# A change to a kernel

A Trainium2 kernel in raw Bass. Each change is traced through the code before it is run; then its result is given, and at the end why.

## The inputs

From the reference program:

~~~python
D_MODEL = 1024
BATCH = 1
SEQ = 256
DEPTH = 2
N_HEADS = 16
HEAD_DIM = D_MODEL // N_HEADS
N_MIXERS = 2
GRID_W = 64
NA_ROWS = 8
NA_COLS = 16
DIL_GROUPS = ((128, 1), (512, 4), (2048, 16))
N_GROUPS = len(DIL_GROUPS)
BAND_BLOCK = 128
D_FF = -(-8 * D_MODEL // (3 * 256)) * 256
RMS_EPS = 1e-6
NEG_INF = -1e30
N_A_LAYERS = (DEPTH + 1) // 2
N_B_LAYERS = DEPTH // 2
MEM_LEN = 256
EPS = 1e-6
N_NORMS = 8
D_FF_2 = 2816
RW_HEADS = 8
RW_HEAD_DIM = 64
RW_WIDTH = RW_HEADS * RW_HEAD_DIM
RW_DECAY_RANK = 64
RW_AAA_RANK = 64
RW_GATE_RANK = 128
RW_LN_EPS = 64e-5
RW_SIZES = (RW_WIDTH, RW_WIDTH, RW_WIDTH, RW_DECAY_RANK, RW_AAA_RANK, RW_GATE_RANK)
RW_IN = 3 * RW_WIDTH + RW_DECAY_RANK + RW_AAA_RANK + RW_GATE_RANK
RT_HEADS = 4
RT_KEY_DIM = 128
RT_VAL_DIM = 128
RT_WIDTH = RT_HEADS * RT_VAL_DIM
RT_CHUNK = 128
RT_ROPE_BASE = 10000.0
RT_SIZES = (RT_HEADS * RT_KEY_DIM, RT_HEADS * RT_KEY_DIM, RT_WIDTH, RT_WIDTH)
RT_IN = 2 * RT_HEADS * RT_KEY_DIM + 2 * RT_WIDTH
def setup_inputs(seed=0):
    out = dict(first_inputs(seed))
    for name, value in second_inputs(seed + 1).items():
        if name != "x":
            out[name + "_2"] = value
    return out
def setup_inputs(seed=0):
    import zlib
    import numpy as np
    out = dict(_drawn_inputs(seed))
    spreads = {}
    factors = {'mem_norm_g_2': 3.376,
     'rw_w2_2': 3.726,
     'rw_a0_2': 3.626,
     'rw_k_k_2': 2.827,
     'rw_ln_g_2': 6.831,
     'rw_ln_b_2': 6.542,
     'rt_gn_g_2': 6.495,
     'rt_gn_b_2': 6.355,
     'dsa_q_norm_g_2': 6.546,
     'dsa_kv_norm_g_2': 8.0,
     'sc_conv_b_2': 55.553}
    for name, (base, spread) in spreads.items():
        noise = np.random.default_rng([zlib.crc32(name.encode()), seed]).standard_normal(out[name].shape)
        drawn = base * np.exp(spread * noise) if base else spread * noise
        out[name] = __import__('jax').numpy.asarray(drawn.astype(out[name].dtype))
    for name, factor in factors.items():
        out[name] = (out[name] * factor).astype(out[name].dtype)
    return out
~~~

## The kernel

This version passes the check below. Parts that the changes do not touch are left out, as marked.

~~~python
from contextlib import ExitStack
import numpy as np
import concourse.bass as bass
from concourse import mybir
P = 128
D = 1024
T = 256
KT = D // P
FF = 2816
FT = FF // P
CHUNK = 2048
HEADS, HD = 16, 64
# ... lines 13 to 49 left out
    two = lambda a: a.reshape(2, P, 512).transpose(1, 0, 2).reshape(P, 1024)
# ... lines 51 to 60 left out
def build_program(nc, stages, wstream, xin, xtok, memin, memtok, vecs_d, gains_d, consts_d, rpb, small, out):
    NCH = n_chunks(stages)
    with ExitStack() as ctx:
# ... lines 64 to 80 left out
        for s_, (kind_, _) in enumerate(stages):
# ... lines 82 to 114 left out
        AR = nc.alloc_sbuf_tensor_at("AR", [P, 2 * FT, T], F32R, offset=ar_at)
# ... lines 116 to 121 left out
        acc = [ctx.enter_context(nc.psum_tensor(f"acc{i}", [P, 512], F32)) for i in range(4)]
        pj = [ctx.enter_context(nc.psum_tensor(f"pj{i}", [P, 512], F32)) for i in range(3)]
        mb = ctx.enter_context(nc.psum_tensor("mb", [P, 512], F32))
# ... lines 125 to 175 left out
        def mm3(o, slot, b, k_hi, k_lo, first, last, inc=None):
# ... lines 177 to 188 left out
        def tile_fm(bank, half, slot, hs=xh, ls=xl, off=0, lofs=0):
# ... lines 190 to 198 left out
        def pair_tm(bank, slot, hs=xh, ls=xl, off=0, lofs=0):
            for t in range(2):
                tt = slice(t * P, (t + 1) * P)
# ... lines 202 to 209 left out
        def link(dve, ins):
            n_v[0] += 1
            ins.then_inc(vchain, 1)
            dve.wait_ge(vchain, n_v[0])
# ... lines 214 to 221 left out
        def act_hi(act, g, gs, it, c):
            if isinstance(g, int) and g + 3 >= NCH:
                return
            act.wait_ge(w_used, g + 1)
            act.wait_ge(w_raw[gs], (it + 2) * 16)
            nc.scalar.activation(whi[:, gs, :], raw[:, gs, :], ACT.Copy).then_inc(w_hi, 1)
        def dve_lo(dve, g, gs):
# ... lines 229 to 231 left out
            nc.vector.tensor_tensor(wlo[:, gs, :], raw[:, gs, :], whi[:, gs, :].bitcast(F32),
                                    ALU.subtract).then_inc(w_lo, 1)
# ... lines 234 to 236 left out
        def first_lo(dve, j):
            dve.wait_ge(w_hi, j + 1)
            nc.vector.tensor_tensor(wlo[:, j, :], raw[:, j, :], whi[:, j, :].bitcast(F32),
                                    ALU.subtract).then_inc(w_lo, 1)
# ... lines 241 to 280 left out
        def bcast_dve(dve, tag, dst, perm=False):
            dve.wait_ge(*at(tag, "bc", 1))
            src = mb[:, 0:T]
# ... lines 284 to 286 left out
        def pre_hi(act, tag, gain, perm, k):
            if tag != "s0pre":
                act.wait_ge(*at(tag, "tr", k + 1))
            src = x_fm(tag, k)
# ... lines 291 to 305 left out
        def pre_lo(dve, tag, gain, perm, k):
# ... lines 307 to 309 left out
            nc.vector.scalar_tensor_tensor(f(xl[:, k, :]), n(x_fm(tag, k)), v(gain, k), f(xh[:, k, :].bitcast(F32)),
                                           ALU.mult, ALU.subtract).then_inc(sg(tag, "lo"), 1)
# ... lines 312 to 373 left out
        def out_pe(pe, w, nk, lo_at, tag, ready, nxt, beside=lambda pe, c: None, fill=keep_busy, kt0=0,
# ... lines 375 to 402 left out
            def body(c, g, gs, it, p, ps):
# ... lines 404 to 407 left out
                for kk in range(2):
                    pe.wait_ge(*at(tag, ready, c * 2 + kk + 1))
                    for b in range(2 if c < early else 0, 4):
                        t, h = divmod(b, 2)
                        tt = slice(t * P, (t + 1) * P)
# ... lines 413 to 545 left out
        def attn_dve(dve, tag, units, u0, finish, after=lambda i: None, busy=(), first=lambda: None):
# ... lines 547 to 581 left out
        def attn_act(act, tag, units, u0, finish, after=lambda i: None):
# ... lines 583 to 590 left out
            def copy_pt(u, U):
                for b, (bank, _, PT) in enumerate(parts(u, U)):
# ... lines 593 to 595 left out
                    nc.scalar.activation(PT, bank[:, 0:U["nk"] // n_parts(U)], ACT.Copy).then_inc(sg(tag, "pts"), 1)
# ... lines 597 to 618 left out
        def split_out(tag, perm, o_bank):
            def dst(a):
                return a if not perm else a.rearrange("p (l r) -> p r l", r=4)
            def src(a):
                return a if not perm else a.rearrange("p (r l) -> p r l", r=4)
            def hi(grp):
                nc.scalar.activation(dst(AR[:, grp, :]), src(o_bank(grp)), ACT.Copy).then_inc(sg(tag, "oh"), 1)
            def lo(dve):
                def f(grp):
                    dve.wait_ge(*at(tag, "oh", grp + 1))
                    nc.vector.tensor_tensor(dst(AR[:, 8 + grp, :]), src(o_bank(grp)),
                                            dst(AR[:, grp, :].bitcast(F32)), ALU.subtract)\
                        .then_inc(sg(tag, "od"), 1)
                return f
            return hi, lo
        def ffn(tag, s, nxt):
# ... lines 635 to 647 left out
            def dve_f(dve, w):
                def body(c, g, gs, it, p, ps):
# ... lines 650 to 661 left out
                    nc.vector.tensor_tensor(AR[:, bass.ds(c + FT, 1), :] if not isinstance(c, int) else AR[:, c + FT, :],
                                            M, (AR[:, bass.ds(c, 1), :] if not isinstance(c, int)
                                                else AR[:, c, :]).bitcast(F32),
                                            ALU.subtract).then_inc(sg(tag, "lo2"), 1)
                chunk_loop(dve, w, FT, body, peel=2, is_proj=True)
                out_dve(dve, w, FT)
            def act_f(act, w):
                def body(c, g, gs, it, p, ps):
# ... lines 670 to 676 left out
                    nc.scalar.activation(AR[:, bass.ds(c, 1), :] if not isinstance(c, int) else AR[:, c, :],
                                         M, ACT.Copy).then_inc(sg(tag, "hi2"), 1)
# ... lines 679 to 731 left out
        def mixer(tag, kind, s, nxt):
# ... lines 733 to 766 left out
            def na_units(ps_):
# ... lines 768 to 770 left out
                for hl, t in ((0, 0), (0, 1), (1, 0), (1, 1)):
                    grp, tt, h = 2 * ps_ + hl, slice(t * P, (t + 1) * P), 4 * ps_ + 2 * hl
# ... lines 773 to 780 left out
            def dil_units(ps_):
# ... lines 782 to 784 left out
                for hl, t in ((0, 0), (0, 1), (1, 0), (1, 1)):
                    grp, b, tt = 2 * ps_ + hl, 3 * hl, slice(t * P, (t + 1) * P)
# ... lines 787 to 796 left out
            def pe_f(pe, w):
# ... lines 798 to 819 left out
                def fill(i):
                    for _ in range(STEPS.get(i, 0)):
# ... lines 822 to 826 left out
                        o, slot = pj[w.p % 3][:, half * T:(half + 1) * T], w.g % 3
                        if c % 3 == 2:
                            wk, tt = slice(k * T, (k + 1) * T), slice(half * P, (half + 1) * P)
# ... lines 830 to 857 left out
            def dve_f(dve, w):
                late = {}
# ... lines 860 to 913 left out
                attn_dve(dve, tag, all_units(0), 0, lo_f(dve), after=behind,
                         busy=[u for u in range(4 * UP) if len(chunks_behind(u))],
                         first=lambda: low_late("first", "whole"))
# ... lines 917 to 937 left out
        def xattn(tag, kind, s, nxt):
            XH = 4
# ... lines 940 to 942 left out
            Q = take(XH, T)
# ... lines 944 to 1039 left out
            def dve_f(dve, w):
                p0 = w.p
                sbank = score_banks(p0)
                def evac(dst, r):
                    dve.wait_ge(w_used, w.g + 1)
                    src = pj[w.p % 3][:, :].rearrange("p (a t) -> p a t", a=2)
# ... lines 1046 to 1075 left out
                def low_part(grp):
                    dve.wait_ge(*A_("oh", 2 * grp + 2))
                    nc.vector.tensor_tensor(pair_of(AR[:, 8:12], grp), mb[:, :], pair_of(AR, grp).bitcast(F32),
                                            ALU.subtract).then_inc(sg(tag, "od"), 2)
# ... lines 1080 to 1102 left out
            def act_f(act, w):
# ... lines 1104 to 1109 left out
                def copied(u):
# ... lines 1111 to 1113 left out
                    nc.scalar.activation(PTb[:, u % 2, :], tbank[u][:, :], ACT.Copy).then_inc(sg(tag, "pts"), 1)
                def high_part(grp):
                    act.wait_ge(*A_("pv", 2 * grp + 2))
                    nc.scalar.activation(pair_of(AR, grp), mb[:, :], ACT.Copy).then_inc(sg(tag, "oh"), 2)
# ... lines 1118 to 1134 left out
        def dsa(tag, kind, s, nxt):
# ... lines 1136 to 1269 left out
            def dve_f(dve, w):
# ... lines 1271 to 1308 left out
                def out_low(k):
                    kt = (k + 4) % 8
                    dve.wait_ge(S("oh"), k + 1 if k < 4 else 8)
                    src = hb[:, kt - 4, :] if kt >= 4 else pj[kt // 2][:, (kt % 2) * T:(kt % 2 + 1) * T]
                    nc.vector.tensor_tensor(AR[:, 8 + kt, :], src, AR[:, kt, :].bitcast(F32), ALU.subtract)\
                        .then_inc(S("rdy"), 1)
# ... lines 1315 to 1381 left out
            def act_f(act, w):
                def copy_q(d, bank):
                    nc.scalar.activation(d.rearrange("p a t -> p (a t)"), bank[:, :], ACT.Copy).then_inc(S("qc"), 1)
# ... lines 1385 to 1422 left out
                for b in range(4):
                    nc.scalar.activation(QL[:, 2 * b:2 * b + 2, :].rearrange("p a t -> p (a t)"), acc[b][:, :],
                                         ACT.Copy).then_inc(S("qlc"), 1)
                def fin(grp):
                    nc.scalar.activation(OL[:, 2 * grp:2 * grp + 2, :].rearrange("p a t -> p (a t)"),
                                         o_pair(grp)[:, :], ACT.Copy).then_inc(sg(tag, "od"), 2)
                def beside_units(i):
                    if i >= 4:
                        k = i - 4
                        act.wait_ge(S("cv"), k + 1)
                        nc.scalar.activation(AR[:, 4 + k, :], hb[:, k, :], ACT.Copy).then_inc(S("oh"), 1)
# ... lines 1434 to 1444 left out
                act.wait_ge(S("rdy"), 8)
# ... lines 1446 to 1451 left out
        def group_norm(dve, Y, n, sq, st, eps):
# ... lines 1453 to 1455 left out
            link(dve, nc.vector.tensor_tensor(Y, Y, st[:, 0:m].unsqueeze(2).to_broadcast([P, m, n]), ALU.subtract))
# ... lines 1457 to 1461 left out
        def rwrt(tag, kind, s, nxt):
            RH, C = 8, 64
            assert FS >= 20800
            def f(at, *shape):
                n = int(np.prod(shape))
                a = F0[:, at:at + n]
                if len(shape) == 2:
                    a = a.rearrange("p (a b) -> p a b", b=shape[1])
                elif len(shape) == 3:
                    a = a.rearrange("p (a b c) -> p a b c", b=shape[1], c=shape[2])
                elif len(shape) == 4:
                    a = a.rearrange("p (a b c d) -> p a b c d", b=shape[1], c=shape[2], d=shape[3])
                return a
# ... lines 1475 to 1481 stand in the diff
            XWG = f(6144, 2, T)
            SCANM = f(6656, T)
            WA2 = f(6912, 512)
            G2 = f(7424, 512)
            AMASK = f(9216, 512)
            LEV = f(9728, 7, C)
# ... lines 1488 to 1494 stand in the diff
            KTt = E2
            E1, KS = L, LD
            T1, T2 = f(10560, 4, T), f(11584, 4, T)
            ZT = [Sb[:, a, :].rearrange("p (u n) -> p u n", n=P) for a in range(2)] + \
                 [PTb[:, a, :].rearrange("p (u n) -> p u n", n=P) for a in range(2)]
            ST = Sb[:, :, :].rearrange("p a (b h n) -> p (a b) h n", b=2, n=C)
# ... lines 1501 to 1503 left out
            q0 = 14656
            RQ, RK = f(0, 4, T), f(1024, 4, T)
            RV = f(2048, 2, 512)
            RG = f(3072, 4, T)
            DEC = f(7936, 4, 512)
            ROC, ROS = f(9984, T), f(10240, T)
# ... lines 1510 to 1516 stand in the diff
            MU1 = sm[:, 0:14]
            SWP = f(10560, P)
            rt_stat = f(0, 32)
# ... lines 1520 to 1526 stand in the diff
            LAM = float(np.exp(-0.5))
            def hrows(h):
                return slice(64 * (h % 2), 64 * (h % 2) + 64)
            def u4(bank):
                return bank[:, 0:4 * C].rearrange("p (a n) -> p a n", n=C)
            halves = (slice(0, 64), slice(64, 128))
            def pe_f(pe, w):
                tt = lambda t: slice(t * P, (t + 1) * P)
                p0 = w.p
                def evacuated(c):
                    pe.wait_ge(pj_free, 3 + p0 + c + 1)
                def swapped(X, banks):
                    for i in range(4):
                        last = nc.tensor.matmul(banks[i // 2][:, (i % 2) * T:(i % 2 + 1) * T], SWP, X[:, i, :],
                                                start=True, stop=True)
                    last.then_inc(Sx("sw"), 1)
                def beside(c):
# ... lines 1544 to 1547 left out
                    elif c == 5:
                        swapped(RQ, (acc[0], acc[1]))
                    elif c == 9:
                        pe.wait_ge(Sx("rot"), 4)
                        for h, bank in enumerate((acc[2], acc[3], acc[0], mb)):
                            for st in range(2):
                                last = nc.tensor.matmul(bank[:, st * T:(st + 1) * T], RK[:, h, tt(st)], RQ[:, h, :],
                                                        start=True, stop=True)
                            last.then_inc(Sx("rs"), 1)
                    elif c == 10:
                        for h in range(4):
                            pe.wait_ge(Sx("rd"), h + 1)
                            for t in range(2):
                                for st in range(t + 1):
                                    last = nc.tensor.matmul(acc[1 + t][:, h * P:(h + 1) * P], STt[:, h, st, tt(t)],
# ... lines 1563 to 1617 left out
                for t in range(2):
                    for i in range(4):
                        last = nc.tensor.transpose(acc[2 + t][:, i * P:(i + 1) * P], V[:, i, tt(t)], ident)
                    last.then_inc(Sx("vt"), 1)
                def turn_retention():
                    pe.wait_ge(Sx("gn"), 1)
                    pe.wait_ge(Sx("ttc"), 2)
                    for h in range(4):
                        for t in range(2):
                            last = nc.tensor.transpose(acc[h // 2][:, (h % 2) * T + t * P:(h % 2) * T + (t + 1) * P],
                                                       O[:, t, h * P:(h + 1) * P], ident)
                    last.then_inc(Sx("rt"), 1)
# ... lines 1630 to 1638 left out
                for x, src in enumerate((BT, KTt)):
                    for t in range(2):
                        bank = (acc[0], acc[1], pj[2], mb)[2 * x + t]
                        for i in range(4):
                            last = nc.tensor.transpose(bank[:, i * P:(i + 1) * P], src[:, i, tt(t)], ident)
                        last.then_inc(Sx("tt"), 1)
# ... lines 1645 to 1671 stand in the diff
                def turned(g):
                    for j in range(4):
                        for rr in halves:
                            last = nc.tensor.matmul(zb[g][rr, j * C:(j + 1) * C], Z[rr, 4 * g + j, :], ident[rr, rr],
# ... lines 1676 to 1680 left out
                for lv in range(1, 6):
                    n = 4 * (lv - 1)
                    for g in range(4):
                        pe.wait_ge(Sx("E"), n + g + 1)
# ... lines 1685 to 1691 stand in the diff
                        pe.wait_ge(Sx("Q"), n + g + 1)
                        if lv == 1:
                            pe.wait_ge(Sx("wyc"), g + 1)
                        else:
# ... lines 1696 to 1702 stand in the diff
                        for g in range(4):
                            pe.wait_ge(Sx("zn"), n + g + 1)
                            turned(g)
                pe.wait_ge(Sx("zn"), 20)
                yb = [pj[0], pj[1], pj[2], mb]
# ... lines 1708 to 1714 stand in the diff
                    for h in range(RH):
                        last = nc.tensor.matmul(yb[2 * t + h % 2][cr, hcol(h)], ART[hrows(h), h // 2, t, 1, cr],
                                                ST[hrows(h), c - 1, h // 2, :], start=first and h < 2, stop=True,
                                                skip_group_check=True)
# ... lines 1719 to 1726 stand in the diff
                    cr = slice(64 * half, 64 * half + 64)
                    if c:
                        pe.wait_ge(Sx("S"), c)
                        for h in range(RH):
                            last = nc.tensor.matmul(acc[h % 2][cr, hcol(h)], ART[hrows(h), h // 2, t, 0, cr],
                                                    ST[hrows(h), c - 1, h // 2, :], start=True, stop=True)
                        last.then_inc(Sx("x"), 1)
                    if c < 3:
                        for h in range(RH):
                            nc.tensor.matmul(acc[3][hrows(h), hcol(h)], TM[cr, 1, t, h * C:(h + 1) * C],
                                             TM[cr, 2, t, h * C:(h + 1) * C], start=h < 2, stop=False,
                                             skip_group_check=True)
                    else:
                        from_state(1, False).then_inc(Sx("y"), 1)
                    if c:
                        pe.wait_ge(Sx("X"), c)
                    for h in range(RH):
                        last = nc.tensor.matmul(acc[2][cr, h * C:(h + 1) * C], Z[cr, 8 * t + h, :],
                                                X1[cr, h * C:(h + 1) * C] if c else W1[cr, 0, h * C:(h + 1) * C],
                                                start=True, stop=True)
                    last.then_inc(Sx("up"), 1)
                    if c > 1:
                        from_state(c, True)
                    pe.wait_ge(Sx("U"), c + 1)
                    if c < 3:
                        for h in range(RH):
                            last = nc.tensor.matmul(acc[3][hrows(h), hcol(h)], TM[cr, 0, t, h * C:(h + 1) * C],
                                                    own(t, h)[cr], start=False, stop=True, skip_group_check=True)
                        last.then_inc(Sx("sp"), 1)
                    if c in (1, 2):
                        from_own(0, range(4 * (c - 1), 4 * c), c == 1)
                from_own(1, range(RH), False).then_inc(Sx("y"), 1)
                def turn_y(pe, c):
                    if c == 1:
                        for t in range(2):
                            pe.wait_ge(Sx("ygn"), t + 1)
                            for i in range(4):
# ... lines 1764 to 1766 left out
                out_pe(pe, w, 8, 8, tag, "rdy", nxt, lambda pe, c: mem_pe(pe, nmt, c), first_keys(w, nmt), 4,
                       inside=turn_y)
            def dve_f(dve, w):
# ... lines 1770 to 1780 left out
                flat = lambda a: a.rearrange("p a t -> p (a t)")
# ... lines 1782 to 1817 left out
                late = []
                for c in range(13):
                    dve.wait_ge(w_used, w.g + 1)
                    bank = pj[w.p % 3]
                    for half in range(2):
                        src = bank[:, half * T:(half + 1) * T]
# ... lines 1824 to 1863 left out
                dve.wait_ge(Sx("rr"), 1)
# ... lines 1865 to 1872 left out
                nc.vector.tensor_tensor(LD, L, LD, ALU.subtract).then_inc(Sx("L"), 1)
# ... lines 1874 to 1888 left out
                nc.vector.scalar_tensor_tensor(BT, A, 0.5, E2, ALU.mult, ALU.mult).then_inc(Sx("tld"), 1)
                nc.vector.tensor_tensor(KTt, K_, E2, ALU.mult).then_inc(Sx("tld"), 1)
                for t in range(2):
                    ts_ = slice(t * P, (t + 1) * P)
                    x = nc.vector.scalar_tensor_tensor(ART[:, :, t, 0, :], KK[:, :, ts_], -1.0, LD[:, :, ts_],
# ... lines 1894 to 1896 left out
                for t in range(2):
                    ts_ = slice(t * P, (t + 1) * P)
                    x = nc.vector.tensor_tensor(ART[:, :, t, 1, :], R[:, :, ts_], E1[:, :, ts_], ALU.mult)
                x.then_inc(Sx("tld"), 1)
                link(dve, nc.vector.tensor_copy(EC, E1.rearrange("p h (c n) -> p h c n", n=C)[:, :, :, C - 1]))
                dve.wait_ge(Sx("bs"), 1)
                for b in range(2):
                    Vb = V[:, 2 * b:2 * b + 2, :]
                    x = nc.vector.tensor_tensor(Vb, Vb, two(pj[b]), ALU.mult)
                x.then_inc(Sx("bvd"), 1)
# ... lines 1907 to 1944 stand in the diff
                    n = 4 * (lv - 1)
                    for g in range(4):
                        us = slice(4 * g, 4 * g + 4)
                        dve.wait_ge(Sx("Zp"), n + g + 1)
                        if lv > 1:
                            dve.wait_ge(Sx("zn"), n - 4 + g + 1)
# ... lines 1951 to 1960 stand in the diff
                    if c:
                        dve.wait_ge(Sx("x"), c)
                        for odd in range(2):
                            hv = lambda a: a.rearrange("p (a b n) -> p a b n", b=2, n=C)[:, :, odd, :]
                            x = nc.vector.tensor_tensor(hv(X1[cr, :]), acc[odd][cr, 0:4 * C].rearrange(
                                "p (a n) -> p a n", n=C), hv(W1[cr, t, :]), ALU.add)
                        x.then_inc(Sx("X"), 1)
                    dve.wait_ge(Sx("up"), c + 1)
                    nc.vector.tensor_copy(Uv(t)[cr], acc[2][cr, :].rearrange("p (a n) -> p a n", n=P))\
                        .then_inc(Sx("U"), 1)
                    if c < 3:
                        dve.wait_ge(Sx("sp"), c + 1)
                        src = acc[3][:, 0:4 * C].rearrange("p (a n) -> p a n", n=C)
                        if c:
                            link(dve, nc.vector.tensor_tensor(ST[:, c, :, :], src, ST[:, c - 1, :, :], ALU.add))
                            src = ST[:, c, :, :]
                        nc.vector.tensor_tensor(ST[:, c, :, :], src, EC[:, :, c:c + 1].to_broadcast([P, 4, C]),
                                                ALU.mult).then_inc(Sx("S"), 1)
                        dve.wait_ge(Sx("S"), c + 1)
                yb = [pj[0], pj[1], pj[2], mb]
                heads = lambda a: a.rearrange("p (h n) -> p h n", n=C)
                spread = lambda a: a.unsqueeze(2).to_broadcast([P, RH, C])
                stat = [[rw_stat[:, 32 * t + 8 * i:32 * t + 8 * i + 8] for i in range(4)] for t in range(2)]
                for t in range(2):
                    dve.wait_ge(Sx("y"), t + 1)
                    for odd in range(2):
                        hv = lambda a: a.rearrange("p (a b n) -> p a b n", b=2, n=C)[:, :, odd, :]
                        x = nc.vector.tensor_tensor(hv(YP[:, t, :]), hv(YP[:, t, :]),
                                                    yb[2 * t + odd][:, 0:4 * C].rearrange("p (a n) -> p a n", n=C), ALU.add)
# ... lines 1990 to 2006 left out
                def low_y(i):
                    dve.wait_ge(Sx("rhi"), 5 + i)
                    nc.vector.tensor_tensor(AR[:, 8 + i, :], YF[:, i, :], AR[:, i, :].bitcast(F32), ALU.subtract)\
                        .then_inc(Sx("rdy"), 1)
# ... lines 2011 to 2025 left out
            def act_f(act, w):
                fl = lambda a: a.rearrange("p a t -> p (a t)")
                p0 = w.p
                late = []
                def beside(c):
                    if c == 10:
# ... lines 2032 to 2035 left out
                        for t in range(2):
                            nc.scalar.activation(O[:, t, :], acc[1 + t][:, :], ACT.Copy).then_inc(Sx("oc"), 1)
                    elif c == 11:
# ... lines 2039 to 2043 left out
                        nc.scalar.activation(fl(OQ), fl(O), ACT.Square).then_inc(Sx("rq"), 1)
                    elif c == 12:
# ... lines 2046 to 2048 left out
                        act.dma_start(AMASK, c_dram("amask")).then_inc(Sx("masks"), 16)
# ... lines 2050 to 2084 left out
                nc.scalar.activation(fl(E2), fl(L), ACT.Exp, scale=-1.0).then_inc(Sx("e"), 1)
                nc.scalar.activation(fl(LD), fl(LD), ACT.Exp).then_inc(Sx("e"), 1)
                act.wait_ge(Sx("e"), 2)
                nc.scalar.activation(fl(E1), fl(L), ACT.Exp).then_inc(Sx("e"), 1)
                act.wait_ge(Sx("lrg"), 1)
                for b in range(2):
                    nc.scalar.activation(fl(G[:, 2 * b:2 * b + 2, :]), acc[b][:, :], ACT.Copy).then_inc(Sx("gc"), 1)
                for t in range(2):
                    act.wait_ge(Sx("vt"), t + 1)
                    nc.scalar.activation(TM[:, 2, t, :], acc[2 + t][:, :], ACT.Copy).then_inc(Sx("vtc"), 1)
                act.wait_ge(pj_free, 3 + p0 + 15)
                act.wait_ge(Sx("bon"), 1)
                nc.scalar.activation(fl(TG), fl(RG), ACT.Tanh).then_inc(Sx("tg"), 1)
                for n in range(4):
                    x, t = divmod(n, 2)
                    act.wait_ge(Sx("tt"), n + 1)
                    nc.scalar.activation(TM[:, x, t, :], (acc[0], acc[1], pj[2], mb)[n][:, :], ACT.Copy)\
                        .then_inc(Sx("ttc"), 1)
                act.wait_ge(Sx("rt"), 1)
                for h in range(4):
                    nc.scalar.activation(O2[:, h // 2, (h % 2) * T:(h % 2 + 1) * T],
                                         acc[h // 2][:, (h % 2) * T:(h % 2 + 1) * T], ACT.Identity,
                                         scale=v("gn_g", h), bias=v("gn_b", h)).then_inc(Sx("yg"), 1)
                zb = [acc[2], acc[3], pj[2], mb]
                def turned(lv):
# ... lines 2110 to 2128 stand in the diff
                for t in range(2):
                    act.wait_ge(Sx("yc"), t + 1)
                    nc.scalar.activation(W1[:, t, :], YP[:, t, :], ACT.Square).then_inc(Sx("yq"), 1)
                act.dma_start(GB, gains_d[s, :, :]).then_inc(sg(f"s{s}post", "g"), 16)
                mem_high(act, nmt, mem_order[0:4])
                act_phase(act, w, 1)
                def high_y(i):
                    act.wait_ge(Sx("yf"), i + 1)
                    nc.scalar.activation(AR[:, i, :], YF[:, i, :], ACT.Copy).then_inc(Sx("rhi"), 1)
# ... lines 2138 to 2145 left out
                act.wait_ge(Sx("rdy"), 8)
                mem_high(act, nmt, mem_order[4:8])
                act_phase(act, w, 1)
            def load(act):
                for dst, src in ((DEC.rearrange("p a n -> p (a n)"), c_dram("decay")), (ROC, c_dram("rot_c")),
                                 (ROS, c_dram("rot_s")), (SCANM, c_dram("scan")), (SWP, c_dram("swap"))):
                    act.dma_start(dst, src).then_inc(Sx("ld"), 16)
                act.dma_start(WA2, small[:, SCOL["wa2"][0]:SCOL["wa2"][0] + 512]).then_inc(Sx("ld"), 16)
                act.dma_start(G2, small[:, SCOL["g2"][0]:SCOL["g2"][0] + 512]).then_inc(Sx("ld"), 16)
            def pool_f(gp):
                gp.wait_ge(Sx("rv"), 1)
                nc.gpsimd.tensor_tensor(rt_stat[:, 24:32], rt_stat[:, 16:24], power[:, 0:1].to_broadcast([P, 8]), ALU.pow)\
                    .then_inc(Sx("rr"), 1)
# ... lines 2159 to 2199 left out
        def _(act):
# ... lines 2201 to 2204 left out
            for i in range(2):
# ... lines 2206 to 2209 left out
                nc.scalar.activation(whi[:, i, :], raw[:, i, :], ACT.Copy).then_inc(w_hi, 1)
# ... lines 2211 to 2213 left out
            nc.scalar.activation(whi[:, 2, :], raw[:, 2, :], ACT.Copy).then_inc(w_hi, 1)
# ... lines 2215 to 2271 left out
def extra_tiles(kind, idx, w):
# ... lines 2273 to 2276 left out
    if kind == "rwrt":
        W = w["ev_w_in_2"][0]
        rt = [1792 + 512 * i + P * h for i in range(4) for h in range(4)]
# ... lines 2280 to 2336 left out
        elif kind in ("na", "dil"):
# ... lines 2338 to 2361 left out
    row = 2 * t[None, :] + p[:, None] // 64
    at = 63 - (p % 64)[:, None, None, None, None] + (4 * ps_[:, None, None, None, None, None] + h[:, None, None]) * 465 \
        + ((7 - row)[:, :, None, None, None] + r[:, None]) * 31 + 15 + c
    return padded[at].reshape(4, P, 2 * 4 * T)
def const_tables():
    f = np.float32
    i = np.arange(P)
    c = {"ident": np.eye(P), "ones": np.ones((P, P)), "blk": (i[:, None] // 64 == i[None] // 64) * 1.0,
         "swap": ((i[:, None] + 64) % P == i[None]) * 1.0,
# ... lines 2371 to 2377 left out
    for t in range(2):
        tq = tok[t * P:(t + 1) * P]
        d = np.abs(tq[:, None] - tok[None])
        own = d[:, t * P:(t + 1) * P]
        same = lambda m: (tq[:, None] - tq[None]) % m == 0
        dist[:, t, :T] = np.where(d <= 64, d, 1e32)
        dist[:, t, T:T + P] = np.where(same(4), own, 1e32)
        dist[:, t, T + P:] = np.where(same(16), own, 1e32)
# ... lines 2386 to 2388 left out
    c["rot_c"] = np.cos(np.concatenate([ang, ang]))
    c["rot_s"] = np.concatenate([-np.sin(ang), np.sin(ang)])
    dec = np.zeros((P, RT_H, 2, T))
    for h in range(RT_H):
        for st in range(2):
# ... lines 2394 to 2403 stand in the diff
    c["causal"] = np.concatenate([np.where(pos[None] <= (t * P + i)[:, None], 0.0, -1e30) for t in range(2)], axis=1)
    return np.concatenate([np.asarray(c[n], f) for n, _ in CONSTS], axis=1)
def small_weights(w):
    s = np.zeros((P, SMALL_N), np.float32)
    for name, a in small_parts(w).items():
        at, n = SCOL[name]
# ... lines 2410 to 2426 left out
~~~

## The check

Each version is built for the chip and then run in the instruction-level simulator with its race detector on. The run must end, and the outputs must be finite and agree with the reference within bounds. A version can fail by a data race, a semaphore race, a deadlock, NaN or inf, wrong values, a read of memory that it has not written, or a refusal by the build. The simulator fills memory that was never written with NaN and refuses most reads of bytes that still belong to an earlier tile.

## Change 1, to the kernel above

~~~diff
--- before.py
+++ after.py
@@ -1475,7 +1475,6 @@
             ART = f(0, 4, 2, 2, P)
             BT = f(2048, 4, T)
             Z = f(2048, 16, C)
-            AD = f(3072, 16, C)
             V = f(4096, 4, T)
             G = f(5120, 4, T)
             TM = f(6144, 3, 2, 512)
@@ -1488,7 +1487,8 @@
             EC = f(10496, 4, 4)
             W1 = f(10560, 2, 512)
             YP = f(11584, 2, 512)
-            AM = f(12608, 16, 4, P)
+            AM = f(12608, 16, 4, C)
+            UO = f(18752, 8, P)
             R, K_, LD, A, KK = (f(12608 + 1024 * i, 4, T) for i in (0, 1, 2, 3, 7))
             L = Sb[:, :, :].rearrange("p a (b t) -> p (a b) t", t=T)
             E2 = PTb[:, :, :].rearrange("p a (b t) -> p (a b) t", t=T)
@@ -1510,7 +1510,7 @@
             STt = f(q0, 4, 2, T)
             O = f(q0 + 2048, 2, 512)
             OQ = f(q0 + 3072, 2, 512)
-            O2 = f(10560, 2, 512)
+            O2 = f(q0 + 3072, 2, 512)
             TG = f(11584, 4, T)
             HW0, HA0 = nt[:, 8:12], nt[:, 12:16]
             KA, KA1 = nt[:, 0:4], nt[:, 4:8]
@@ -1520,7 +1520,7 @@
             SS16, RS16 = f(32, 16), f(48, 16)
             M2 = f(5120, 2, T)
             YF = f(0, 4, T)
-            rw_stat = AM[:, 8, 3, :]
+            rw_stat = f(q0 + 2432, P)
             Sx = lambda n: sem(f"{tag}_{n}")
             nmt = f"s{int(tag[1:]) + 1}m"
             RKs = P ** -0.5
@@ -1645,27 +1645,32 @@
                 pe.wait_ge(Sx("tld"), 4)
                 pe.wait_ge(Sx("vtc"), 2)
                 ub = [acc[2], acc[3], pj[0], pj[1]]
-                for u in range(16):
-                    t, h = divmod(u, 8)
-                    rr = hrows(h)
-                    if u == 2:
+                for pr in range(8):
+                    t, hp = divmod(pr, 4)
+                    if pr == 2:
+                        turn_retention()
                         pe.wait_ge(Sx("bvd"), 1)
-                    elif u == 4:
-                        turn_retention()
-                    if u >= 4:
-                        pe.wait_ge(Sx("am"), u - 3)
-                    ar = ART[rr, h // 2, t, :, :].rearrange("p a n -> p (a n)")
-                    nc.tensor.matmul(ub[u % 4][:, 0:T], BT[rr, h // 2, tt(t)], ar, start=True, stop=True)
-                    last = nc.tensor.matmul(ub[u % 4][:, T:2 * T], KTt[rr, h // 2, tt(t)], ar, start=True, stop=True)
+                    if pr >= 4:
+                        pe.wait_ge(Sx("am"), pr - 3)
+                    for x, src in enumerate((BT, KTt)):
+                        for swap in range(2):
+                            for b in range(2):
+                                rr, cr = halves[b], halves[b ^ swap]
+                                at = slice(t * P + cr.start, t * P + cr.stop)
+                                last = nc.tensor.matmul(ub[pr % 4][cr, b * T + x * P:b * T + (x + 1) * P].rearrange(
+                                    "p (a n) -> p a n", n=C), src[rr, hp, at], ART[rr, hp, t, :, cr],
+                                    start=True, stop=True)
                     last.then_inc(Sx("ap"), 1)
-                pe.wait_ge(Sx("am"), 16)
                 pe.wait_ge(Sx("ttc"), 4)
                 pe.wait_ge(Sx("yg"), 4)
                 for kind_, banks in ((2, (acc[0], acc[1])), (3, (pj[0], pj[1]))):
                     for u in range(16):
                         t, h = divmod(u, 8)
-                        last = nc.tensor.matmul(banks[t][:, h * C:(h + 1) * C], AM[:, u, kind_, :],
-                                                TM[:, 2, t, h * C:(h + 1) * C], start=True, stop=True)
+                        if kind_ == 2 and u % 2 == 0:
+                            pe.wait_ge(Sx("am"), u // 2 + 1)
+                        for rr in halves:
+                            last = nc.tensor.matmul(banks[t][rr, h * C:(h + 1) * C], AM[rr, u, kind_, :],
+                                                    TM[rr, 2, t, h * C:(h + 1) * C], start=True, stop=True)
                     last.then_inc(Sx("wy"), 1)
                 zb = [acc[2], acc[3], pj[2], mb]
                 za = [acc[0], acc[1], pj[0], pj[1]]
@@ -1685,7 +1690,7 @@
                         pe.wait_ge(Sx("zt"), n + g + 1)
                         for j in range(4):
                             for rr in halves:
-                                last = nc.tensor.matmul(zb[g][rr, j * C:(j + 1) * C], AM[rr, 4 * g + j, 2, 0:C],
+                                last = nc.tensor.matmul(zb[g][rr, j * C:(j + 1) * C], AM[rr, 4 * g + j, 2, :],
                                                         ZT[g][rr, j, 0:C], start=True, stop=True)
                         last.then_inc(Sx("Qp"), 1)
                     for g in range(4):
@@ -1696,7 +1701,7 @@
                             pe.wait_ge(Sx("zn"), n - 4 + g + 1)
                         for j in range(4):
                             for rr in halves:
-                                last = nc.tensor.matmul(za[g][rr, j * C:(j + 1) * C], AM[rr, 4 * g + j, 3, 0:C],
+                                last = nc.tensor.matmul(za[g][rr, j * C:(j + 1) * C], AM[rr, 4 * g + j, 3, :],
                                                         Z[rr, 4 * g + j, :], start=True, stop=True)
                         last.then_inc(Sx("Zp"), 1)
                     if lv < 5:
@@ -1708,7 +1713,7 @@
                 def hcol(h):
                     return slice((h // 2) * C, (h // 2 + 1) * C)
                 def own(t, h):
-                    return AM[:, 4 * t + h // 2, 2, (h % 2) * C:(h % 2 + 1) * C]
+                    return UO[:, 4 * t + h // 2, (h % 2) * C:(h % 2 + 1) * C]
                 def from_state(c, first):
                     t, half = divmod(c, 2)
                     cr = slice(64 * half, 64 * half + 64)
@@ -1719,8 +1724,10 @@
                     return last
                 def from_own(t, heads, first):
                     for h in heads:
-                        last = nc.tensor.matmul(yb[2 * t + h % 2][:, hcol(h)], AM[:, 8 * t + h, 1, :], own(t, h),
-                                                start=first and h < 2, stop=True, skip_group_check=True)
+                        for rr in halves:
+                            last = nc.tensor.matmul(yb[2 * t + h % 2][rr, hcol(h)], AM[rr, 8 * t + h, 1, :],
+                                                    own(t, h)[rr], start=first and h < 2, stop=True,
+                                                    skip_group_check=True)
                     return last
                 for c in range(4):
                     t, half = divmod(c, 2)
@@ -1907,38 +1914,36 @@
                 ub = [acc[2], acc[3], pj[0], pj[1]]
                 dve.wait_ge(Sx("tld"), 4)
                 dve.wait_ge(Sx("masks"), 32)
-                for u in range(16):
-                    if u == 8:
-                        dve.wait_ge(Sx("rt"), 1)
-                    dve.wait_ge(Sx("ap"), u + 1)
-                    nc.vector.tensor_tensor(AM[:, u].rearrange("p a n -> p (a n)"), ub[u % 4][:, :], AMASK, ALU.mult)\
-                        .then_inc(Sx("am"), 1)
-                dve.wait_ge(Sx("am"), 16)
-                dve.wait_ge(Sx("tg"), 1)
-                link(dve, nc.vector.scalar_tensor_tensor(flat(TG), flat(TG), 1.0, flat(RG), ALU.add, ALU.mult))
-                dve.wait_ge(Sx("yg"), 4)
-                nc.vector.tensor_tensor(flat(O2), flat(TG), flat(O2), ALU.mult).then_inc(Sx("rend"), 1)
-                link(dve, nc.vector.tensor_copy(AD[halves[0]], AM[halves[0], :, 0, halves[0]]))
-                dve.wait_ge(Sx("ad"), 1)
+                for pr in range(8):
+                    if pr == 4:
+                        dve.wait_ge(Sx("tg"), 1)
+                        nc.vector.scalar_tensor_tensor(flat(TG), flat(TG), 1.0, flat(RG), ALU.add, ALU.mult)\
+                            .then_inc(Sx("tgr"), 1)
+                    dve.wait_ge(Sx("ap"), pr + 1)
+                    nc.vector.tensor_tensor(AM[:, 2 * pr:2 * pr + 2].rearrange("p u a n -> p (u a n)"), ub[pr % 4][:, :],
+                                            AMASK, ALU.mult).then_inc(Sx("am"), 1)
+                dve.wait_ge(Sx("am"), 8)
                 for g in range(4):
-                    nc.vector.tensor_tensor(Z[:, 4 * g:4 * g + 4, :], AD[:, 4 * g:4 * g + 4, :],
+                    nc.vector.tensor_tensor(Z[:, 4 * g:4 * g + 4, :], AM[:, 4 * g:4 * g + 4, 0, :],
                                             LEV[:, 0, None, :].to_broadcast([P, 4, C]), ALU.mult).then_inc(Sx("zm"), 1)
                 for g in range(4):
                     dve.wait_ge(Sx("zm"), g + 1)
                     nc.vector.tensor_tensor(Z[:, 4 * g:4 * g + 4, :], Z[:, 4 * g:4 * g + 4, :],
                                             LEV[:, 6, None, :].to_broadcast([P, 4, C]), ALU.add).then_inc(Sx("zi"), 1)
+                dve.wait_ge(Sx("tgr"), 1)
+                dve.wait_ge(Sx("yg"), 4)
+                nc.vector.tensor_tensor(flat(O2), flat(TG), flat(O2), ALU.mult).then_inc(Sx("rend"), 1)
                 def level(lv, g):
-                    nc.vector.tensor_tensor(AM[:, 4 * g:4 * g + 4, 2, 0:C], AD[:, 4 * g:4 * g + 4, :],
+                    nc.vector.tensor_tensor(AM[:, 4 * g:4 * g + 4, 2, :], AM[:, 4 * g:4 * g + 4, 0, :],
                                             LEV[:, lv, None, :].to_broadcast([P, 4, C]), ALU.mult).then_inc(Sx("E"), 1)
                 za = [acc[0], acc[1], pj[0], pj[1]]
-                dve.wait_ge(Sx("wy"), 2)
+                dve.wait_ge(Sx("wy"), 1)
                 for g in range(4):
                     level(1, g)
-                dve.wait_ge(Sx("rhi"), 4)
-                nc.vector.tensor_tensor(flat(AR[:, 12:16, :]), flat(O2), flat(AR[:, 4:8, :].bitcast(F32)), ALU.subtract)\
-                    .then_inc(Sx("rdy"), 4)
-                dve.wait_ge(Sx("rdy"), 4)
+                dve.wait_ge(Sx("rend"), 1)
                 for g in range(4):
+                    if g == 2:
+                        dve.wait_ge(Sx("wy"), 2)
                     nc.vector.tensor_copy((W1, YP)[g // 2][:, g % 2, :], za[g][:, :]).then_inc(Sx("wyc"), 1)
                 dve.wait_ge(Sx("zi"), 4)
                 for lv in range(1, 6):
@@ -1951,10 +1956,14 @@
                         nc.vector.tensor_tensor(Z[:, us, :], Z[:, us, :], u4(za[g]), ALU.add).then_inc(Sx("zn"), 1)
                         if lv < 5:
                             level(lv + 1, g)
-                    if 2 <= lv < 5:
+                    if lv == 1:
+                        dve.wait_ge(Sx("rhi"), 4)
+                        nc.vector.tensor_tensor(flat(AR[:, 12:16, :]), flat(O2), flat(AR[:, 4:8, :].bitcast(F32)),
+                                                ALU.subtract).then_inc(Sx("rdy"), 4)
+                    elif lv < 5:
                         dve_lo(dve, late[lv - 2], late[lv - 2] % 3)
                 dve.wait_ge(Sx("zn"), 20)
-                Uv = lambda t: AM[:, 4 * t:4 * t + 4, 2, :]
+                Uv = lambda t: UO[:, 4 * t:4 * t + 4, :]
                 for c in range(4):
                     t, half = divmod(c, 2)
                     cr = slice(64 * half, 64 * half + 64)
@@ -2110,19 +2119,18 @@
                     for g in range(4):
                         act.wait_ge(Sx("ZTp"), 4 * lv + g + 1)
                         nc.scalar.activation(ZT[g][:, :, 0:C], u4(zb[g]), ACT.Copy).then_inc(Sx("zt"), 1)
-                act.wait_ge(Sx("am"), 16)
-                act.wait_ge(Sx("rend"), 1)
-                nc.scalar.activation(AD[halves[1]], AM[halves[1], :, 0, halves[1]], ACT.Copy).then_inc(Sx("ad"), 1)
-                nc.scalar.activation(fl(AR[:, 4:8, :]), fl(O2), ACT.Copy).then_inc(Sx("rhi"), 4)
+                for g in late:
+                    act_hi(act, g, g % 3, g // 3, 0)
                 turned(0)
                 for lv in range(1, 6):
                     for g in range(4):
                         act.wait_ge(Sx("Qp"), 4 * (lv - 1) + g + 1)
-                        nc.scalar.activation(AM[:, 4 * g:4 * g + 4, 3, 0:C], u4(zb[g]), ACT.Copy).then_inc(Sx("Q"), 1)
+                        nc.scalar.activation(AM[:, 4 * g:4 * g + 4, 3, :], u4(zb[g]), ACT.Copy).then_inc(Sx("Q"), 1)
+                    if lv == 1:
+                        act.wait_ge(Sx("rend"), 1)
+                        nc.scalar.activation(fl(AR[:, 4:8, :]), fl(O2), ACT.Copy).then_inc(Sx("rhi"), 4)
                     if lv < 5:
                         turned(lv)
-                    if lv < 4:
-                        act_hi(act, late[lv - 1], late[lv - 1] % 3, late[lv - 1] // 3, 0)
                     if lv == 1:
                         mem_load(act, nmt)
                 mem_squares(act, nmt, [a.bitcast(mybir.dt.bfloat16) for a in (PTb[:, 1, :], AMASK)])
@@ -2394,10 +2402,8 @@
             rel = pos[None] - (st * P + i)[:, None]
             dec[:, h, st] = np.where(rel >= 0, (1 - 2.0 ** (-5.0 - h)) ** np.maximum(rel, 0), 0)
     c["decay"] = dec.reshape(P, -1)
-    same = i[:, None] // 64 == i[None] // 64
-    strict, incl = same & (i[:, None] < i[None]), same & (i[:, None] <= i[None])
-    c["amask"] = np.concatenate([strict, incl, strict, incl], axis=1)
     r, q = i[:, None] % 64, i[None, 0:64]
+    c["amask"] = np.concatenate([r < q, r <= q] * 4, axis=1)
     c["levels"] = np.concatenate([(r // (2 * s) == q // (2 * s)) & (r % (2 * s) < s) & (q % (2 * s) >= s)
                                   for s in (1, 2, 4, 8, 16, 32)] + [r == q], axis=1)
     c["scan"] = np.broadcast_to(pos % 64 != 0, (P, T))
~~~

### Trace

1. Hunks in order.
- Layout: `AD` removed; `AM` shrinks to `(16, 4, C)`, F0 floats 12608..16704; new `UO` at 18752..19776; `O2` moves from 10560 to 17728..18752 (the bytes of `OQ`); `rw_stat` becomes 17088..17216.
- PE "ap" loop: 8 pair trips into `ub = [acc[2], acc[3], pj[0], pj[1]]`, each of 8 matmuls with 64-row contraction and 64-partition output; `turn_retention` and the `bvd` wait at `pr == 2`; the `am` 16 wait removed.
- PE "wy" loop: per-half matmuls, `am` waits inside.
- PE level loops, `own`, `from_own`: new `AM` slices, `UO`, per-half matmuls into `yb`.
- DVE: 8 `am` ops, new semaphore `tgr`, `AD` reads become `AM[..., 0, :]`, `wy` waits split, low part of `O2` moved into `lv == 1`, `Uv` on `UO`.
- ACT: `ad` copy removed, `act_hi` calls moved forward, `rhi` copy moved into `lv == 1`.
- Host: `amask` becomes `[r < q, r <= q] * 4`.

2. Shapes and values of the "ap" loop. Output `ub[pr % 4][cr, b*256 + x*128 : +128]` viewed as `[64, 2, 64]`; stationary `src[rr, hp, at]` is `[64, 64]`; moving `ART[rr, hp, t, :, cr]` is `[64, 2, 64]`. Columns run (b, x, a, n), so DVE's `AM[:, 2*pr:2*pr+2]` gets unit `u = 2*pr + b = 8t + 2hp + b`, kind `2x + a`. Head `2hp + b` has rows `halves[b]`, matching `hrows`. The mask is 8 blocks of 64 = 512 columns, strict on kinds 0 and 2, inclusive on 1 and 3, as in the old order. The old mask zeroed the cross-chunk blocks, so dropping them keeps the values.

3. Tiles and banks of the same loop, trip `pr = 0`, bank `acc[2]`, `x = 0`:
- swap 0, b 0: rows 0..63, output partitions 0..63, columns 0..127.
- swap 0, b 1: rows 64..127, output partitions 64..127, columns 256..383.
- swap 1, b 0: rows 0..63, output partitions 64..127, columns 0..127.
- swap 1, b 1: rows 64..127, output partitions 0..63, columns 256..383.
Then `x = 1` repeats with columns shifted by 128.
Do two row tiles write one bank × quadrant with nothing between them? The second matmul comes from the row tile at 64 and writes quadrants 2 and 3 of `acc[2]`. The third comes from the row tile at 0 and writes quadrants 2 and 3 of `acc[2]`. They are neighbours on PE, with no wait and no increment between them; only `last.then_inc(Sx("ap"), 1)` follows the eighth. The fourth (rows 64, partitions 0..63) and the fifth (rows 0, partitions 0..63) form the same pair on quadrants 0 and 1.

4. Does program order separate them? The Trainium skill, "TensorE: Matmul & The Clock Gate", says matmuls start and end in program order, yet those on different row groups overlap in time, a few nanoseconds apart. The Trainium skill, "PSUM — Partial Sum Buffer", says different row tiles may not access one bank at once, that software must synchronise them, and that two such writes into one bank × quadrant were measured to raise the collision error; disjoint columns of a bank do not help. The old loop put each head in bank `ub[u % 4]`, so rows 0..63 and rows 64..127 never shared a bank. The new loop breaks that: a bank conflict from the first trip, on every trip.

5. The other per-half matmuls. In "wy", the level loops and `from_own`, `rr` is both the row tile and the output partitions. Rows 0..63 write only quadrants 0 and 1, rows 64..127 only 2 and 3, so no quadrant sees two row tiles inside those loops. In `from_own`, `start=first and h < 2` fires once per half for h = 0 (bank `yb[0]`) and h = 1 (`yb[1]`); each start clears only its own quadrants, and later heads overwrite on clear bits.

6. Written-bits in "ap": every matmul has `start=True, stop=True` and nothing accumulates, so clearing bits leaves the data of earlier matmuls readable. All 128 × 512 elements are written per trip.

7. `am` and bank reuse. PE at `pr = 4` waits `am >= 1` (DVE has read `acc[2]`), at `pr = 7` `am >= 4`. `bvd` precedes the first write of `pj[0]` at `pr = 2`. In "wy", kind 2, u = 0 waits 1, u = 8 waits 5, u = 14 waits 8. Kind 3 writes `pj[0]`, `pj[1]` after `am >= 8`, when DVE has read trips 6 and 7. DVE increments `am` eight times, which matches.

8. New `AM` bytes. Trip `pr` writes 12608 + 512·pr onward; trip 4 starts at 14656, trip 7 ends at 16704, exactly where `O` begins. The removed `rt` wait protected `O`, now outside `AM`. `STt` (14656..16704) was read by PE at `c == 10`, before the matmuls behind `ap`. `R`, `K_`, `LD`, `A` have their printed DVE readers before `dve.wait_ge(Sx("tld"), 4)`.

9. `O2` on `OQ`. ACT writes `O2` after `rt`, which follows `pe.wait_ge(Sx("gn"), 1)`; the readers of `OQ` are left out. `rw_stat` lies in `O`, read by `turn_retention` long before `y`. `UO` ends at 19776 where `KK` begins. DVE writes `Uv(t)[cr]` before PE reads `own(t, h)[cr]` behind `U`; `from_own(0, ...)` runs at c = 1 after `U >= 2`, with both halves written.

10. `TG` shares 11584.. with `YP`. The `rend` op reads `TG` after `tgr`; `dve.wait_ge(Sx("rend"), 1)` precedes the `YP` copies. `W1` at 10560 is no longer `O2`; its copies follow `wy >= 1`, `YP`'s follow `wy >= 2`.

11. `level(1, g)` now waits `wy >= 1` only. It overwrites kind 2, read by the kind 2 pass that `wy` 1 closes; the kind 3 pass reads kind 3. ACT overwrites kind 3 after `Qp`, which PE issues after the whole "wy" loop.

12. Cycles. DVE at `pr == 4` waits `tg`; ACT's tanh needs `pj_free` and `bon`, whose increments are left out, and comes before the `ttc` copies PE awaits at `pr == 2`, so it is past by then. ACT's `rhi` copy needs `rend`, issued before DVE's level loop. DVE waits `rhi >= 4` after `zn` 4; ACT reaches it after Q 1..4. The early `act_hi` calls wait `w_used` and `w_raw`; the contents of `late` are left out. `rdy` loses its `wait_ge(…, 4)`; the many waits on `zn`, `S` in DVE lie between it and `low_y`.

13. Weighing. Values, counts and SBUF reuse close. The one fault that follows from printed lines is step 3: adjacent matmuls of different row tiles writing the same quadrants of `acc[2]` unsynchronised, met at `pr = 0` on every run. The swap order keeps same-swap neighbours apart but not the pair across swaps. The forecast is a PSUM bank conflict reported as a data race, with some chance that the detector treats PE order as sufficient.

Verdict before the run: it fails with a data race (chance of passing: 30 in 100).

### Result

The version failed with a data race.

~~~text
PsumBankConflict: PSUM bank conflict (core 0): PE WRITE(acc2) and the earlier PE WRITE(acc2) both use PSUM bank 2, partitions 64-95, and nothing orders them: the earlier instruction is PE instruction #7906 and engine PE is only synchronized with PE instructions through #7884. PSUM collision: two Tensor Engine matmuls from different row tiles (stationary operands at SBUF partitions 64 and 0, tiling mode 64x64) write the same PSUM bank quadrant (partitions 64-127 and 64-127) without ordering. The PE array runs different row tiles of one tiling mode concurrently; on trn2 this is NRT error 1004 (PSUM_COLLISION) at 4 or more fp32 columns per matmul and silently wrong sums at 1-2 columns.
Prior Instruction I-11944 :  PE Matmult out=[dt.float32@acc2_set+33024:[[512, 64], [1, 128]]] in=[dt.float32@F0_51_set+1355840:[[21184, 64], [128, 2], [1, 64]], dt.float32@F0_51_set+1357888:[[21184, 64], [1, 64]]] start_tensor_calc=True stop_tensor_calc=True tile_size=(64, 64) tile_position=(64, 64) 
Current Instruction I-11945 :  PE Matmult out=[dt.float32@acc2_set+32768:[[512, 64], [1, 128]]] in=[dt.float32@F0_51_set+64:[[21184, 64], [128, 2], [1, 64]], dt.float32@F0_51_set+2112:[[21184, 64], [1, 64]]] start_tensor_calc=True stop_tensor_calc=True tile_size=(64, 64) tile_position=(0, 64) 
~~~

## Trying a fix

Step 3 found this: its second matmul is I-11944, acc2 column 256, tile (64, 64); its third is I-11945, column 0, tile (0, 64). Both write partitions 64-127 unordered. Each head needs its own bank. Split `from_own` repeats the slip against `from_state(1, False)` and `from_state(3, True)`.

~~~diff
--- before.py
+++ after.py
@@ -1652,5 +1652,5 @@
                         pe.wait_ge(Sx("bvd"), 1)
                     if pr >= 4:
-                        pe.wait_ge(Sx("am"), pr - 3)
+                        pe.wait_ge(Sx("am"), pr // 2 * 2 - 2)
                     for x, src in enumerate((BT, KTt)):
                         for swap in range(2):
@@ -1658,5 +1658,6 @@
                                 rr, cr = halves[b], halves[b ^ swap]
                                 at = slice(t * P + cr.start, t * P + cr.stop)
-                                last = nc.tensor.matmul(ub[pr % 4][cr, b * T + x * P:b * T + (x + 1) * P].rearrange(
+                                o_at = (pr % 2) * T + x * P
+                                last = nc.tensor.matmul(ub[2 * (pr // 2 % 2) + b][cr, o_at:o_at + P].rearrange(
                                     "p (a n) -> p a n", n=C), src[rr, hp, at], ART[rr, hp, t, :, cr],
                                     start=True, stop=True)
@@ -1667,6 +1668,6 @@
                     for u in range(16):
                         t, h = divmod(u, 8)
-                        if kind_ == 2 and u % 2 == 0:
-                            pe.wait_ge(Sx("am"), u // 2 + 1)
+                        if kind_ == 2 and u % 4 == 0:
+                            pe.wait_ge(Sx("am"), u // 2 + 2)
                         for rr in halves:
                             last = nc.tensor.matmul(banks[t][rr, h * C:(h + 1) * C], AM[rr, u, kind_, :],
@@ -1746,4 +1747,8 @@
                     else:
                         from_state(1, False).then_inc(Sx("y"), 1)
+                    if c > 1:
+                        from_state(c, True)
+                    if c == 2:
+                        from_own(0, range(4, 8), False)
                     if c:
                         pe.wait_ge(Sx("X"), c)
@@ -1753,6 +1758,4 @@
                                                 start=True, stop=True)
                     last.then_inc(Sx("up"), 1)
-                    if c > 1:
-                        from_state(c, True)
                     pe.wait_ge(Sx("U"), c + 1)
                     if c < 3:
@@ -1761,6 +1764,6 @@
                                                     own(t, h)[cr], start=False, stop=True, skip_group_check=True)
                         last.then_inc(Sx("sp"), 1)
-                    if c in (1, 2):
-                        from_own(0, range(4 * (c - 1), 4 * c), c == 1)
+                    if c == 1:
+                        from_own(0, range(4), True)
                 from_own(1, range(RH), False).then_inc(Sx("y"), 1)
                 def turn_y(pe, c):
@@ -1920,7 +1923,9 @@
                         nc.vector.scalar_tensor_tensor(flat(TG), flat(TG), 1.0, flat(RG), ALU.add, ALU.mult)\
                             .then_inc(Sx("tgr"), 1)
-                    dve.wait_ge(Sx("ap"), pr + 1)
-                    nc.vector.tensor_tensor(AM[:, 2 * pr:2 * pr + 2].rearrange("p u a n -> p (u a n)"), ub[pr % 4][:, :],
-                                            AMASK, ALU.mult).then_inc(Sx("am"), 1)
+                    dve.wait_ge(Sx("ap"), pr // 2 * 2 + 2)
+                    u0 = pr // 2 * 4
+                    nc.vector.tensor_tensor(AM[:, u0:u0 + 4].rearrange("p (j b) a n -> p j b (a n)", b=2)[:, :, pr % 2, :],
+                                            ub[pr % 4][:, :].rearrange("p (j n) -> p j n", j=2),
+                                            AMASK.rearrange("p (j n) -> p j n", j=2), ALU.mult).then_inc(Sx("am"), 1)
                 dve.wait_ge(Sx("am"), 8)
                 for g in range(4):
~~~

Even heads now use only acc[2] and pj[0], odd heads acc[3] and pj[1], so no `ap` bank sees two row tiles. The moved `from_own` and `from_state` calls precede `up`; the later `U` waits order them before the opposing writes. No semaphore or SBUF is added. The changed `ap` and `am` counts, the strided `AM` view and faults hidden behind the first message are the remaining risks; a pass is more likely than not. Chance of passing: 77 in 100.

The patched version passed the check.

The run bears out the cure for `ap`: each of the four banks in that loop now takes one row tile (not run on a chip). "Each head needs its own bank" is too strong: one row tile per bank × quadrant, or a completion wait, would do. The moved `from_state` and `from_own` calls close the two other places by code reading; no run tested them alone. Given up: DVE's masking now waits for two trips at a time.

## Why change 1 failed

The rule is in the Trainium skill, "PSUM — Partial Sum Buffer": different row tiles of one tiling mode must not write one bank × quadrant unsynchronised. The old loop had full 128-partition outputs but gave each head `ub[u % 4]`, so each bank saw one row tile.

A chip would be harmed: the skill gives error 1004 from 4 fp32 columns per matmul, and these write 128.

The trace in hindsight. Step 3 decided it. The result settles step 13's doubt about PE order: the detector does not accept it.

Step 13 is false, by code reading, in "The one fault that follows from printed lines". `from_state(3, True)` writes `yb[2]` partitions 64 to 127 from rows 0 to 63, then `from_own(1, ...)` writes them from rows 64 to 127. The wait on `U` between them covers only `up`, issued earlier. Step 5 looked only inside each loop. In `yb[0]`, `from_own(0, ...)` at `c = 2` writes partitions 64 to 127 from rows 64 to 127, and at `c = 3` `from_state(1, False)` writes them from rows 0 to 63; the wait on `S` between them covers only `sp`, issued before that `from_own`. No run showed either conflict. The patched version issues `from_state(3, True)` and that `from_own` before the `up` matmuls of their trips, so that the wait on `U` which follows orders each pair.

Steps 8, 9 and 12 rested partly on left-out lines. The addresses and counts recount correctly.

To carry over. When a change splits matmuls into 64-row tiles, list for each PSUM bank × quadrant which row tiles write it, both within the loop and against neighbouring loops on the same banks. Two different row tiles of one tiling mode need a completion wait or an explicit drain between them, or separate banks or quadrants.
